# A change to a kernel

A Trainium2 kernel in raw Bass. Each change is traced through the code before it is run; then its result is given, and at the end why.

## The inputs

From the reference program:

~~~python
D_MODEL = 1024
BATCH = 1
SEQ = 512
DEPTH = 1
HEAD_DIM = 64
DIFF_HEADS = 4
DIFF_VDIM = 2 * HEAD_DIM
DIFF_WIDTH = DIFF_HEADS * DIFF_VDIM
DIL_HEADS = 4
DIL_WIDTH = DIL_HEADS * HEAD_DIM
DIL_WINDOWS = (128, 512, 2048)
DIL_DILATIONS = (1, 4, 16)
DIL_NKEYS = DIL_WINDOWS[0] // DIL_DILATIONS[0] + 1
MEM_HEADS = 4
MEM_WIDTH = MEM_HEADS * HEAD_DIM
N_MEM = 256
D_MIX = DIFF_WIDTH + DIL_WIDTH + MEM_WIDTH
C_DIFF_Q = 0
C_DIFF_K = C_DIFF_Q + DIFF_WIDTH
C_DIFF_V = C_DIFF_K + DIFF_WIDTH
C_DIL_Q = C_DIFF_V + DIFF_WIDTH
C_DIL_K = C_DIL_Q + DIL_WIDTH
C_DIL_V = C_DIL_K + DIL_WIDTH
C_MEM_Q = C_DIL_V + DIL_WIDTH
D_IN = C_MEM_Q + MEM_WIDTH
Q_BLOCK = 128
DIL_Q_BLOCK = 64
N_EXPERTS = 32
TOP_K = 4
D_FF = D_MODEL
SWIGLU_ALPHA = 1.702
SWIGLU_LIMIT = 7.0
MOE_BLOCK = 256
NORM_EPS = 1e-5
kernel_name = "hymba_diff_dilated_mem_moe_block"
_drawn_inputs = setup_inputs
def setup_inputs(seed: int = 0) -> dict:
    key = jax.random.key(seed)
    ks = jax.random.split(key, 18)
    f32 = jnp.float32
    def nrm(k, shape, scale):
        return jax.random.normal(k, shape, f32) * scale
    return {
        "x": nrm(ks[0], (BATCH, SEQ, D_MODEL), 1.0),
        "mem": nrm(ks[1], (BATCH, N_MEM, D_MODEL), 1.0),
        "attn_norm_g": 1.0 + nrm(ks[2], (DEPTH, D_MODEL), 0.02),
        "mem_norm_g": 1.0 + nrm(ks[3], (DEPTH, D_MODEL), 0.02),
        "w_in": nrm(ks[4], (DEPTH, D_MODEL, D_IN), D_MODEL ** -0.5),
        "diff_lambda_qk": nrm(ks[5], (DEPTH, 4, HEAD_DIM), 0.1),
        "diff_subln_g": 1.0 + nrm(ks[6], (DEPTH, DIFF_VDIM), 0.02),
        "w_mem_kv": nrm(ks[7], (DEPTH, D_MODEL, 2 * MEM_WIDTH), D_MODEL ** -0.5),
        "w_out": nrm(ks[8], (DEPTH, D_MIX, D_MODEL), D_MIX ** -0.5),
        "ffn_norm_g": 1.0 + nrm(ks[9], (DEPTH, D_MODEL), 0.02),
        "w_router": nrm(ks[10], (DEPTH, D_MODEL, N_EXPERTS), D_MODEL ** -0.5),
        "b_router": nrm(ks[11], (DEPTH, N_EXPERTS), 0.01),
        "w_gate_up": nrm(ks[12], (DEPTH, N_EXPERTS, D_MODEL, 2 * D_FF), D_MODEL ** -0.5),
        "b_gate_up": nrm(ks[13], (DEPTH, N_EXPERTS, 2 * D_FF), 0.01),
        "w_down": nrm(ks[14], (DEPTH, N_EXPERTS, D_FF, D_MODEL), D_FF ** -0.5),
        "b_down": nrm(ks[15], (DEPTH, N_EXPERTS, D_MODEL), 0.01),
        "final_norm_g": 1.0 + nrm(ks[16], (D_MODEL,), 0.02),
    }
def setup_inputs(seed=0):
    import zlib
    import numpy as np
    out = dict(_drawn_inputs(seed))
    spreads = {}
    factors = {'mem_norm_g': 6.366,
     'b_gate_up': 23.871,
     'b_down': 27.567,
     'final_norm_g': 8.171,
     'diff_lambda_qk': 3.029,
     'diff_subln_g': 6.07,
     'ffn_norm_g': 3.053,
     'b_router': 4.22}
    for name, (base, spread) in spreads.items():
        noise = np.random.default_rng([zlib.crc32(name.encode()), seed]).standard_normal(out[name].shape)
        drawn = base * np.exp(spread * noise) if base else spread * noise
        out[name] = __import__('jax').numpy.asarray(drawn.astype(out[name].dtype))
    for name, factor in factors.items():
        out[name] = (out[name] * factor).astype(out[name].dtype)
    return out
~~~

## The kernel

This version passes the check below. Parts that the changes do not touch are left out, as marked.

~~~python
import math
from contextlib import ExitStack
import numpy as np
import concourse.bass as bass
from concourse import mybir
F32 = mybir.dt.float32
F32R = mybir.dt.float32r
I32 = mybir.dt.int32
U32 = mybir.dt.uint32
ALU = mybir.AluOpType
ACT = mybir.ActivationFunctionType
AX_X = mybir.AxisListType.X
P = 128
D = 1024
KT = D // P
S = 512
NT = S // P
MEM = 256
DH = 64
HEADS = 4
DIL = ((128, 1), (512, 4), (2048, 16))
E = 32
TOPK = 4
FF = 1024
# ... lines 25 to 30 left out
UC = 512
HALF = KT // 2 * UC
# ... lines 33 to 36 left out
C_IDENT, C_TRI, C_ONES, C_IOTA = 0, P, 2 * P, 3 * P
# ... lines 38 to 41 left out
def position_tables():
    p = np.arange(P)[:, None]
    dist = p - (np.arange(S)[None, :] - (S - P))
    slopes = [2.0 ** (-8.0 * (i + 1) / 8) for i in range(8)]
    out = np.full((8, P, S), NEG, np.float32)
    for h in range(HEADS):
# ... lines 48 to 50 left out
        out[HEADS + h] = np.where(count > 0, term, NEG)
    return out.astype(np.float32)
def constants():
# ... lines 54 to 59 left out
    for t in range(NT):
        c[:, C_TOK + t] = t * P + p + 1
    c[:, C_IDLE] = S + p + 1
# ... lines 63 to 78 stand in the diff
    x_rows = x.rearrange("b (t p) d -> p (b t) d", p=P)
    mem_rows = mem.rearrange("b (t p) d -> p (b t) d", p=P)
    out_rows = out.rearrange("b (t p) d -> p (b t) d", p=P)
    h_dram = nc.dram_tensor("normed_rows", (S, D), F32).ap()
# ... lines 83 to 89 stand in the diff
    with ExitStack() as ctx:
        def sb(name, shape, dt):
            return ctx.enter_context(nc.sbuf_tensor(name, shape, dt))
        def sem(name):
            return ctx.enter_context(nc.semaphore(name))
        raw = sb("raw", [P, 6, HALF], F32)
        w_hi = sb("w_hi", [P, 4, HALF], F32R)
        w_lo = sb("w_lo", [P, 4, HALF], F32R)
        R = sb("turned", [P, 2 * KT * S], F32R)
        F = sb("arena", [P, 15360], F32)
        cst = sb("cst", [P, N_CONST], F32)
        gains = sb("gains", [P, 3 * KT + 1], F32)
        stat = sb("stat", [P, 8, 8], F32)
        nrm = sb("nrm", [P, 4, 16], F32)
        lamw = sb("lamw", [P, 8], F32)
        psum = [ctx.enter_context(nc.psum_tensor(f"bank{i}", [P, 512], F32)) for i in range(8)]
        ident = cst[:, C_IDENT:C_IDENT + P]
# ... lines 107 to 111 left out
        act_hi = R[:, 0:KT * S].rearrange("p (k s) -> p k s", k=KT)
        act_lo = R[:, KT * S:].rearrange("p (k s) -> p k s", k=KT)
        xr = F[:, 0:4096].rearrange("p (t d) -> p t d", t=NT)
        mr = F[:, 4096:6144].rearrange("p (t d) -> p t d", t=2)
        junk = F[:, 13312:14336]
        lam_in = F[:, 14336:14592].rearrange("p (a d) -> p a d", a=4)
        gain_rows = F[0:3 * KT + 1, 14592:14592 + P]
        qk = F[:, 0:7168].rearrange("p (i s) -> p i s", i=14)
        dil_v = F[:, 7168:8192].rearrange("p (t n) -> p t n", t=NT)
        mem_v = F[:, 8192:8704].rearrange("p (t n) -> p t n", t=2)
        mem_k = F[:, 8704:9216].rearrange("p (t n) -> p t n", t=2)
        pos = F[:, 9216:13312].rearrange("p (h u) -> p h u", h=8)
# ... lines 124 to 131 stand in the diff
        def small(n):
            at[0] += n
            assert at[0] <= 12288
            return F[:, at[0] - n:at[0]]
# ... lines 136 to 143 left out
        picked_slot = F[:, 9728:10240].rearrange("p (t k e) -> p t k e", t=NT, k=TOPK)
# ... lines 145 to 156 left out
        lane_hot = F[:, 12288:14336].rearrange("p (i s) -> p i s", i=NT * TOPK)
        blk_hot = F[:, 8192:10496].rearrange("p (i j b) -> p i j b", i=NT * TOPK, j=3)
        e_cmp = F[:, 8192:9728].rearrange("p (b e) -> p b e", b=MAX_BLOCKS)
        tabs = F[:, 14336:14336 + 8 * MAX_BLOCKS].rearrange("p (i b) -> p i b", i=8)
        tok_f, gate_t, exp_f, idle_f = (tabs[:, i, :] for i in range(4))
        sum_row_i = tabs[:, 4, :].bitcast(I32)
        tok_i = tabs[:, 5, :].bitcast(I32)
        exp_i = tabs[:, 6, :].bitcast(I32)
# ... lines 165 to 174 stand in the diff
        hx, lx = (R[:, i * D:(i + 1) * D].rearrange("p (k s) -> p k s", k=KT) for i in (0, 1))
        ha, la = (R[:, i * D:(i + 1) * D].rearrange("p (k s) -> p k s", k=KT) for i in (2, 3))
        bias = R[:, 4 * D:7 * D]
        pick = R[:, 7 * D:7 * D + P]
        pick_y = R[:, 7 * D + P:7 * D + 2 * P]
        gains_turned, gains_ready = sem("gains_turned"), sem("gains_ready")
        const_in, gains_in, mem_in, x_in, pos_in, lam_in_s = (
            sem(n) for n in ("const_in", "gains_in", "mem_in", "x_in", "pos_in", "lam_in_s"))
        raw_in = [sem(f"raw_in{i}") for i in range(6)]
        hi_ready, lo_ready, half_used = sem("hi_ready"), sem("lo_ready"), sem("half_used")
        dve_seq = sem("dve_seq")
        squares = sem("squares")
        normed = sem("normed")
        turn_in, turn_hi, turn_lo = sem("turn_in"), sem("turn_hi"), sem("turn_lo")
        proj_in, proj_out = sem("proj_in"), sem("proj_out")
# ... lines 190 to 197 stand in the diff
        ht_in, ht_out, lg_in, lg_out = sem("ht_in"), sem("ht_out"), sem("lg_in"), sem("lg_out")
        top_ready, gates_e = sem("top_ready"), sem("gates_e")
        gather_go, scatter_go = sem("gather_go"), sem("scatter_go")
        chosen_ready, rank_in, hot_ready, tab_in, tab_ready = (
            sem(n) for n in ("chosen_ready", "rank_in", "hot_ready", "tab_in", "tab_ready"))
        bias_in_s, bias_ready = sem("bias_in_s"), sem("bias_ready")
        idx_ready, h_in, y_sent, x1_sent = (sem(n) for n in ("idx_ready", "h_in", "y_sent", "x1_sent"))
        xtp_done, xhi_ready, xlo_ready = sem("xtp_done"), sem("xhi_ready"), sem("xlo_ready")
        atp_done, ahi_ready, alo_ready = sem("atp_done"), sem("ahi_ready"), sem("alo_ready")
        pick_ready, pick_y_ready, ybias_done = sem("pick_ready"), sem("pick_y_ready"), sem("ybias_done")
        gu_done, gu_free, gate_ready, sig_ready, prod_ready, act_ready = (
            sem(n) for n in ("gu_done", "gu_free", "gate_ready", "sig_ready", "prod_ready", "act_ready"))
        y_free = sem("y_free")
        gf_in, fin_in, fin_out = sem("gf_in"), [sem(f"fin_in{t}") for t in range(NT)], sem("fin_out")
        out_sent = sem("out_sent")
        tasks = attention_tasks()
        real = {t: i for i, t in enumerate(t for t in tasks if t and t[0] != "mix")}
        turned = {t: i for i, t in enumerate(t for t in tasks if t)}
        by_turn = list(turned)
# ... lines 217 to 224 stand in the diff
            return t is not None and t[0] != "mix"
        def n_keys(t):
            return MEM if t[0] == "mem" else P * (t[2] + 1)
# ... lines 228 to 251 stand in the diff
                eng.wait_ge(half_used, 2 * TILES[n][0] + 2)
            else:
                eng.wait_ge(proj_in, sum(not t[5] for t in TILES[:n + 1]))
# ... lines 255 to 260 left out
        def _(sp):
            sp.dma_start(mr, mem_rows).then_inc(mem_in, 16)
            sp.dma_start(cst[:, :], const).then_inc(const_in, 16)
            for i, g in enumerate((attn_norm_g, mem_norm_g, ffn_norm_g)):
                sp.dma_start(gain_rows[i * KT:(i + 1) * KT, :], g.rearrange("o (k p) -> (o k) p", p=P)).then_inc(gains_in, 16)
            sp.dma_start(gain_rows[3 * KT:, :], diff_subln_g).then_inc(gains_in, 16)
            def first_phase(half):
                u, k0 = half // 2, half % 2 * (KT // 2)
                sp.dma_start(raw[:, half % 4, :].rearrange("p (k n) -> p k n", k=KT // 2),
                             phase_a[u][:, k0:k0 + KT // 2, :]).then_inc(raw_in[half % 4], 16)
            first_phase(0)
            first_phase(1)
            sp.dma_start(xr, x_rows).then_inc(x_in, 16)
            for half in range(2, 2 * PHASE_A_UNITS):
                if half >= 4:
                    sp.wait_ge(lo_ready, half - 3)
# ... lines 277 to 284 stand in the diff
                        sp.wait_ge(lo_ready, 11 + 2 * m + h if b is None else b * 12 + (11 + 2 * m + h))
                    sp.dma_start(raw[:, raw_slot(m, h), :].rearrange("p (k n) -> p k n", k=KT // 2),
                                 gu_dram[bass.ds(e, 1), :, h * (KT // 2):(h + 1) * (KT // 2), c * UC:(c + 1) * UC]
                                 .rearrange("e p k n -> p (e k) n")).then_inc(raw_in[raw_slot(m, h)], 16)
            def down(e, c, m, b=None):
                for h in range(2):
                    sp.wait_ge(lo_ready, 11 + 2 * m + h if b is None else b * 12 + (11 + 2 * m + h))
                    k0 = c * (KT // 2) + h * (KT // 4)
                    sp.dma_start(raw[:, raw_slot(m, h), :].rearrange("p (k n) -> p k n", k=KT // 4),
                                 dn_dram[bass.ds(e, 1), :, k0:k0 + KT // 4, :]
                                 .rearrange("e p k n -> p (e k) n")).then_inc(raw_in[raw_slot(m, h)], 16)
            sp.wait_ge(lo_ready, 14)
            gate_up(0, 0, 0)
            sp.wait_ge(lo_ready, 16)
            gate_up(0, 1, 1)
            sp.wait_ge(mix_lo, 2 * NT)
# ... lines 301 to 307 stand in the diff
            gate_up(0, 3, 3)
            sp.wait_ge(tab_ready, 1)
            loops = sp.value_load(loops_i[0:1, :], min_val=E - 1, max_val=MAX_LOOPS)
            gate_up(sp.value_load(exp_i[0:1, 1:2], min_val=0, max_val=E - 1), 0, 4)
            down(0, 0, 5)
            with sp.Fori(1, loops) as b:
                before, e, after = (sp.value_load(exp_i[0:1, bass.ds(b + i, 1)], min_val=0, max_val=E - 1)
# ... lines 315 to 318 left out
                down(before, 1, 3, b)
                gate_up(after, 0, 4, b)
                down(e, 0, 5, b)
            before = sp.value_load(exp_i[0:1, bass.ds(loops - 1, 1)], min_val=0, max_val=E - 1)
            e = sp.value_load(exp_i[0:1, bass.ds(loops, 1)], min_val=0, max_val=E - 1)
            gate_up(e, 1, 0, loops)
            gate_up(e, 2, 1, loops)
            gate_up(e, 3, 2, loops)
            down(before, 1, 3, loops)
            down(e, 0, 4, loops)
# ... lines 329 to 338 stand in the diff
        def _(pool):
            pool.dma_start(lam_in, diff_lambda_qk.to_broadcast([P, 4, DH])).then_inc(lam_in_s, 16)
            pool.wait_ge(exp_done, NR)
            pool.dma_start(w_rt, w_router[0].rearrange("(k p) e -> p k e", p=P)).then_inc(router_in, 16)
            pool.dma_start(br_row, b_router).then_inc(router_in, 16)
            pool.wait_ge(normed, 6 + NT)
# ... lines 345 to 354 stand in the diff
                n = n if isinstance(n, int) else pool.snap(n)
                pool.tensor_copy(idx_gather, tok_i[:, column]).then_inc(idx_ready, 1)
                pool.wait_ge(idx_ready, n)
                pool.sem_inc(gather_go, 1)
                pool.indirect_dma_start(h_row, None, h_dram,
# ... lines 360 to 364 left out
            def scatter(b, n_idx):
                copied, rows, sent = pool.snap(n_idx), pool.snap(b + 2), pool.snap(b * 16 + 16)
                pool.wait_ge(y_sent, sent)
                pool.tensor_copy(idx_scatter, sum_row_i[:, bass.ds(b, 1)]).then_inc(idx_ready, 1)
                pool.wait_ge(idx_ready, copied)
                pool.wait_ge(y_free, rows)
                pool.sem_inc(scatter_go, 1)
                pool.indirect_dma_start(sum_dram, bass.IndirectOffsetOnAxis(idx_scatter, 0),
                                        y_row, None, compute_op=ALU.add).then_inc(y_sent, 16)
# ... lines 374 to 379 left out
            pool.wait_ge(y_sent, loops * 16 + 32)
            pool.wait_ge(h_in, loops * 16 + 32)
        @block.scalar
        def _(a):
            def hi(half, slot, raw_ap, raw_sem, value):
                a.wait_ge(raw_sem, value)
                if not isinstance(half, int) or half >= 4:
                    a.wait_ge(half_used, half - 3)
                a.activation(w_hi[:, slot, :], raw_ap, ACT.Copy).then_inc(hi_ready, 1)
            def hi_a(half):
                hi(half, half % 4, raw[:, half % 4, :], raw_in[half % 4], 16 * (half // 4 + 1))
            def hi_m(m, h, b=None):
                half = 16 + 2 * m + h
# ... lines 393 to 395 left out
            def mean_square(src, col):
                a.activation(junk, src, ACT.Square, scale=1.0 / math.sqrt(D),
                             accum_out=nrm[:, 0, col:col + 1]).then_inc(squares, 1)
# ... lines 399 to 404 left out
            hi_a(1)
# ... lines 406 to 411 left out
            a.wait_ge(normed, 2)
            for t in range(NT):
                a.wait_ge(squares, 2 + t)
                mean_square(xr[:, t, :], t)
            a.wait_ge(lam_dots, 1)
            a.activation(lamw[:, 2:4], lamw[:, 0:2], ACT.Exp).then_inc(lam_exp, 1)
            hi_a(2)
            hi_a(3)
            def proj_evac(n, dst, width):
                wait_tile(a, n)
                a.activation(dst, psum[proj_bank(n)][:, 0:width], ACT.Copy).then_inc(proj_out, 1)
            for j in range(2):
                proj_evac(j, mem_k[:, j, :], MEM)
            for t in range(2):
                proj_evac(2 + t, mem_v[:, t, :], MEM)
            for k in range(KT):
# ... lines 428 to 441 stand in the diff
                    proj_evac(DONE[i], *dsts[DONE[i] - 4])
                if i in SPLIT:
                    hi_a(SPLIT[i])
                t = task(i - LAG_T)
                if t is not None:
                    ti = turned[t]
                    a.wait_ge(pt_in, ti + 1)
                    if t[0] == "mix":
                        src = psum[4 + ti % 2][:, :].rearrange("p (k s) -> p k s", k=4)
                        dst = act_hi[:, 4 * t[1]:4 * t[1] + 4, t[2] * P:(t[2] + 1) * P]
                        a.activation(dst, src, ACT.Copy,
                                     scale=g_mix if t[1] == 0 else 1.0).then_inc(pt_out, 1)
                    else:
                        r = real[t]
                        if r >= 2:
                            a.wait_ge(pv_done, r - 1)
                        n = n_keys(t)
                        a.activation(pt[:, r % 2, 0:n], psum[4 + ti % 2][:, 0:n], ACT.Copy).then_inc(pt_out, 1)
                t = task(i)
                if is_real(t):
                    r = real[t]
                    st = stat[:, r % 8, :]
                    n = n_keys(t)
                    a.wait_ge(max_done, r + 1)
                    if t[0] == "mem":
                        if r >= 2:
                            a.wait_ge(pt_in, turned_index(r - 2) + 1)
                        a.activation(probs[:, r % 2, 0, 0:n], psum[2 * (r % 2)][:, 0:n], ACT.Exp,
                                     bias=st[:, 2:3], scale=SCALE, accum_out=st[:, 4:5]).then_inc(exp_done, 1)
                    else:
                        branches = 2 if t[0] == "diff" else 1
                        for j in range(branches):
                            ins = a.activation(probs[:, r % 2, j, 0:n], probs[:, r % 2, j, 0:n], ACT.Exp,
                                               bias=st[:, 2 + j:3 + j], accum_out=st[:, 4 + j:5 + j])
                        ins.then_inc(exp_done, 1)
# ... lines 477 to 483 stand in the diff
                    a.wait_ge(ht_in, i + 1)
                    if t >= 2:
# ... lines 486 to 508 left out
            def y_out(used, column, sent):
                a.wait_ge(half_used, used)
                a.wait_ge(y_sent, sent)
# ... lines 512 to 580 left out
            turn_act(1, b * 2 + 2)
            hi_m(5, 1, b)
            y_out(b * 12 + (16 + 2 * 5 + 2), bass.ds(b, 1), b * 16 + 16)
# ... lines 584 to 590 stand in the diff
            def link(ins):
# ... lines 592 to 599 stand in the diff
                for _ in range(3):
                    link(v.scalar_tensor_tensor(out=t1, in0=y, scalar=-0.5, in1=y, op0=ALU.mult, op1=ALU.mult))
                    link(v.tensor_tensor(t2, t1, ms, ALU.mult))
                    link(v.scalar_tensor_tensor(out=y, in0=t2, scalar=1.5, in1=y, op0=ALU.add, op1=ALU.mult))
            def lo(half, slot, raw_ap):
                v.wait_ge(hi_ready, half + 1)
                v.tensor_tensor(w_lo[:, slot, :], raw_ap, w_hi[:, slot, :].bitcast(F32),
                                ALU.subtract).then_inc(lo_ready, 1)
            def lo_a(half):
                lo(half, half % 4, raw[:, half % 4, :])
            def lo_m(m, h, b=None):
                half = 16 + 2 * m + h
                lo(half if b is None else b * 12 + half, half % 4, raw[:, raw_slot(m, h), :])
            v.wait_ge(gains_turned, 1)
            link(v.tensor_copy(gains[:, :], psum[0][:, 0:3 * KT + 1]))
            v.tensor_scalar(g_mix, g_mix, 1.0 - LAM_INIT, None, ALU.mult).then_inc(gains_ready, 1)
            v.wait_ge(gains_ready, 1)
            v.wait_ge(squares, 2)
            rsqrt(2)
            for t in range(2):
                v.tensor_scalar(mr[:, t, :], mr[:, t, :], nrm[:, 1, t:t + 1], None, ALU.mult).then_inc(normed, 1)
            lo_a(0)
            lo_a(1)
            for k in range(KT):
                v.wait_ge(turn_hi, k + 1)
                v.scalar_tensor_tensor(out=act_lo[:, k, 0:MEM], in0=psum[k][:, 0:MEM], scalar=g_mem[:, k:k + 1],
                                       in1=act_hi[:, k, 0:MEM].bitcast(F32), op0=ALU.mult,
                                       op1=ALU.subtract).then_inc(turn_lo, 1)
            v.wait_ge(lam_in_s, 16)
            for j in range(2):
                link(v.tensor_tensor_reduce(lam_in[:, 2 * j, :], lam_in[:, 2 * j, :], lam_in[:, 2 * j + 1, :],
                                            1.0, 0.0, ALU.mult, ALU.add, lamw[:, j:j + 1]))
            v.tensor_copy(lamw[:, 6:8], lamw[:, 0:2]).then_inc(lam_dots, 1)
            v.wait_ge(squares, 2 + NT)
            rsqrt(NT)
            for t in range(NT):
                v.tensor_scalar(xr[:, t, :], xr[:, t, :], nrm[:, 1, t:t + 1], None, ALU.mult).then_inc(normed, 1)
# ... lines 637 to 640 left out
            link(v.tensor_scalar(lamw[:, 5:6], lamw[:, 4:5], LAM_INIT, None, ALU.subtract))
            for k in range(KT):
                v.wait_ge(turn_hi, KT + k + 1)
# ... lines 644 to 650 stand in the diff
                r = real[t]
                st = stat[:, r % 8, :]
                n = n_keys(t)
                v.wait_ge(sc_ready, r + 1)
                if t[0] == "mem":
                    link(v.tensor_reduce(st[:, 0:1], psum[2 * (r % 2)][:, 0:n], AX_X, ALU.max))
                    v.tensor_scalar(st[:, 2:3], st[:, 0:1], -SCALE, None, ALU.mult).then_inc(max_done, 1)
                    return
                if r >= 2:
                    v.wait_ge(pt_in, turned_index(r - 2) + 1)
                branches = 2 if t[0] == "diff" else 1
                table = t[1] if t[0] == "diff" else HEADS + t[1]
                for j in range(branches):
                    link(v.tensor_tensor_reduce(probs[:, r % 2, j, 0:n], psum[2 * (r % 2) + j][:, 0:n],
                                                pos[:, table, S - n:S], SCALE, NEG, ALU.add, ALU.max,
                                                st[:, j:j + 1]))
                v.tensor_scalar(st[:, 2:2 + branches], st[:, 0:branches], -1.0, None,
                                ALU.mult).then_inc(max_done, 1)
            def combine(t):
                r = real[t]
                st = stat[:, r % 8, :]
                n = n_keys(t)
                v.wait_ge(exp_done, r + 1)
                if t[0] != "diff":
# ... lines 675 to 677 left out
                link(v.tensor_scalar(st[:, 7:8], st[:, 7:8], lamw[:, 5:6], None, ALU.mult))
                p1, p2 = probs[:, r % 2, 0, 0:n], probs[:, r % 2, 1, 0:n]
                link(v.tensor_scalar(p1, p1, st[:, 6:7], None, ALU.mult))
                v.scalar_tensor_tensor(out=p1, in0=p2, scalar=st[:, 7:8], in1=p1, op0=ALU.mult,
                                       op1=ALU.add).then_inc(prob_ready, 1)
            mixes = [0]
            def finish(t):
                if t[0] == "mix":
                    ti = turned[t]
                    mixes[0] += 1
                    v.wait_ge(pt_out, ti + 1)
                    src = psum[4 + ti % 2][:, :].rearrange("p (k s) -> p k s", k=4)
                    part = (slice(None), slice(4 * t[1], 4 * t[1] + 4), slice(t[2] * P, (t[2] + 1) * P))
                    v.scalar_tensor_tensor(out=act_lo[part], in0=src, scalar=g_mix if t[1] == 0 else 1.0,
                                           in1=act_hi[part].bitcast(F32), op0=ALU.mult,
                                           op1=ALU.subtract).then_inc(mix_lo, 1)
                    return
                kind, h, qb = t
                r = real[t]
# ... lines 697 to 726 stand in the diff
                    add_residual(DONE[i])
                if is_real(task(i)):
                    soft(task(i))
                if is_real(task(i - 1)):
                    combine(task(i - 1))
                if task(i - LAG_V) is not None:
                    finish(task(i - LAG_V))
                if i in SPLIT:
                    lo_a(SPLIT[i])
            v.wait_ge(router_in, 32)
            v.tensor_tensor(w_rt, w_rt, g_ffn.unsqueeze(2).to_broadcast([P, KT, E]), ALU.mult).then_inc(router_g, 1)
# ... lines 738 to 744 stand in the diff
                link(v.max(top[:, t, :], lg[:, t, :]))
                link(v.max_index(top_i[:, t, :], top[:, t, :], lg[:, t, :]))
                if t < NT - 1:
                    lo_m(t // 2, t % 2)
            v.tensor_scalar(ntop, top[:, :, 0], -1.0, None, ALU.mult).then_inc(top_ready, 1)
            link(v.tensor_copy(top_f, top_i))
            link(v.tensor_tensor(picked, iota[:, 0:E].unsqueeze(1).unsqueeze(1).to_broadcast([P, NT, TOPK, E]),
                                 top_f[:, :, 0:TOPK].unsqueeze(3).to_broadcast([P, NT, TOPK, E]), ALU.is_equal))
            link(v.tensor_tensor(chosen, picked[:, :, 0, :], picked[:, :, 1, :], ALU.add))
            link(v.tensor_tensor(chosen, chosen, picked[:, :, 2, :], ALU.add))
            v.tensor_tensor(chosen, chosen, picked[:, :, 3, :], ALU.add).then_inc(chosen_ready, 1)
# ... lines 756 to 759 left out
            link(v.tensor_scalar(n_blk, count, float(P), 1.0, ALU.is_gt, ALU.add))
            for j in (2, 3):
                link(v.scalar_tensor_tensor(out=n_blk, in0=count, scalar=float(P * j), in1=n_blk,
                                            op0=ALU.is_gt, op1=ALU.add))
# ... lines 764 to 809 left out
            v.wait_ge(bias_in_s, 64)
# ... lines 811 to 839 left out
            def clamp(c, n):
# ... lines 841 to 846 left out
                v.scalar_tensor_tensor(out=prod_c[:, c % 2, :], in0=up_c[:, c % 2, :], scalar=1.0,
                                       in1=gate_c[:, c % 2, :], op0=ALU.add, op1=ALU.mult).then_inc(prod_ready, 1)
            def activate(c, n):
                v.wait_ge(sig_ready, n)
                v.wait_ge(prod_ready, n)
                v.tensor_tensor(act[:, c * 256:(c + 1) * 256], prod_c[:, c % 2, :], sig_c[:, c % 2, :],
                                ALU.mult).then_inc(act_ready, 1)
# ... lines 854 to 933 left out
            turn_act(1, b * 2 + 2)
            lo_m(5, 1, b)
            v.wait_ge(gf_in, 16)
# ... lines 937 to 943 stand in the diff
            def three(bank, a, b, first=False, last=False):
                pe.matmul(bank, a[0], b[0], start=first, stop=False)
                pe.matmul(bank, a[0], b[1], start=False, stop=False)
                return pe.matmul(bank, a[1], b[0], start=False, stop=last)
            def w_part(slot, c0, c1):
                return w_hi[:, slot, c0:c1], w_lo[:, slot, c0:c1]
            def project(n, part=None):
                u, width, turned_out, c0, s0, is_last = TILES[n]
                bank = psum[proj_bank(n)][:, 0:width]
                for k in range(KT) if part is None else range(part * (KT // 2), (part + 1) * (KT // 2)):
                    half = 2 * u + k // 4
                    at0 = k % 4 * UC + c0
                    if k % 4 == 0:
                        pe.wait_ge(lo_ready, half + 1)
                    if turned_out:
                        ins = three(bank, w_part(half % 4, at0, at0 + P),
                                    (act_hi[:, k, s0:s0 + width], act_lo[:, k, s0:s0 + width]), k == 0, k == KT - 1)
                    else:
                        ins = three(bank, (act_hi[:, k, s0:s0 + P], act_lo[:, k, s0:s0 + P]),
                                    w_part(half % 4, at0, at0 + width), k == 0, k == KT - 1)
                    if is_last and k == 3:
                        ins.then_inc(half_used, 1)
                if part != 0:
                    ins.then_inc(half_used if is_last else proj_in, 1)
            def fill(n, part):
                if part != 1:
                    if n < N_IN:
                        pe.wait_ge(proj_out, n)
                    else:
                        pe.wait_ge(mix_lo, NT + (n - N_IN) // 2 + 1)
                        if proj_bank(n) == 0:
                            pe.wait_ge(exp_done, NR)
                        elif n == N_IN:
                            pe.wait_ge(proj_out, n)
                        else:
                            pe.wait_ge(wo_done, n - N_IN)
# ... lines 980 to 982 left out
            pe.transpose(psum[0][:, 0:3 * KT + 1], gain_rows, ident[0:3 * KT + 1, 0:3 * KT + 1]).then_inc(gains_turned, 1)
            pe.wait_ge(gains_ready, 1)
            pe.wait_ge(normed, 2)
            for k in range(KT):
                for t in range(2):
                    ins = pe.transpose(psum[k][:, t * P:(t + 1) * P], mr[:, t, k * P:(k + 1) * P], ident)
# ... lines 989 to 992 left out
            pe.wait_ge(normed, 6)
            pe.wait_ge(proj_out, 4)
            for k in range(KT):
                for t in range(NT):
                    ins = pe.transpose(psum[k][:, t * P:(t + 1) * P], xr[:, t, k * P:(k + 1) * P], ident)
                ins.then_inc(turn_in, 1)
            pe.wait_ge(turn_lo, 2 * KT)
            for n in range(4, N_DENSE):
                if n >= 8:
                    pe.wait_ge(proj_out, n - 3)
                project(n)
            pe.wait_ge(proj_out, N_DENSE)
            for i in range(ALL_STEPS):
                t = task(i)
# ... lines 1007 to 1017 stand in the diff
                            rows = slice(j * DH, (j + 1) * DH)
                            ins = pe.matmul(psum[2 * (r % 2) + j][:, 0:n], qk[rows, h, q0:q0 + P],
                                            qk[rows, 4 + h, 0:n], start=True, stop=True)
                    else:
                        rows = slice(h % 2 * DH, (h % 2 + 1) * DH)
                        q_tile, keys = (8, qk[rows, 10 + h // 2, 0:n]) if kind == "dil" \
                            else (12, mem_k[rows, h // 2, :])
                        ins = pe.matmul(psum[2 * (r % 2)][:, 0:n], qk[rows, q_tile + h // 2, q0:q0 + P], keys,
# ... lines 1026 to 1029 left out
                t = task(i - LAG_T)
                if t is not None:
                    ti = turned[t]
# ... lines 1033 to 1047 stand in the diff
                        for kb in range(n_keys(t) // P):
                            ins = pe.transpose(psum[4 + ti % 2][:, kb * P:(kb + 1) * P],
                                               probs[:, r % 2, 0, kb * P:(kb + 1) * P], ident)
                    ins.then_inc(pt_in, 1)
                t = task(i - LAG_V)
                if is_real(t):
# ... lines 1054 to 1061 stand in the diff
                                  "dil": dil_v[:, kb, h * DH:(h + 1) * DH],
                                  "mem": mem_v[:, kb % 2, h * DH:(h + 1) * DH]}[kind]
                        ins = pe.matmul(psum[out_bank(r)][:, 0:P if kind == "diff" else DH],
                                        pt[:, r % 2, kb * P:(kb + 1) * P], values,
                                        start=kb == 0, stop=kb == nb - 1)
                    ins.then_inc(pv_done, 1)
            pe.wait_ge(exp_done, NR)
            pe.wait_ge(out_done, NR)
            pe.wait_ge(router_in, 32)
            pe.wait_ge(router_g, 1)
            for t in range(NT):
                pe.wait_ge(normed, 6 + t + 1)
                for q in range(2):
# ... lines 1075 to 1077 left out
                    for k in range(4):
                        ins = pe.transpose(psum[i % 4][:, k * P:(k + 1) * P],
                                           xn[:, t, (4 * q + k) * P:(4 * q + k + 1) * P], ident)
# ... lines 1081 to 1101 left out
            def half_in(m, h, b):
                half = 16 + 2 * m + h
                pe.wait_ge(lo_ready, half + 1 if b is None else b * 12 + (half + 1))
                return half % 4
            def gate_up(m, c, b, n_free, rows=None, n_pick=None, turns=None):
                pe.wait_ge(gu_free, n_free)
                for h in range(2):
                    slot = half_in(m, h, b)
                    if rows is not None:
                        pe.wait_ge(xlo_ready, rows[h])
# ... lines 1112 to 1128 left out
            def turn_acts(q, n):
                pe.wait_ge(act_ready, n)
                for k in range(4):
                    c0 = (4 * q + k) * P
# ... lines 1133 to 1141 left out
            def down(m, u, b, n_act, turn=None):
                pe.wait_ge(alo_ready, n_act)
                for h in range(2):
                    slot = half_in(m, h, b)
                    for kk in range(2):
                        k = 4 * u + 2 * h + kk
                        for c in range(2):
                            at0 = kk * D + c * 512
# ... lines 1150 to 1202 left out
~~~

## The check

Each version is built for the chip and then run in the instruction-level simulator with its race detector on. The run must end, and the outputs must be finite and agree with the reference within bounds. A version can fail by a data race, a semaphore race, a deadlock, NaN or inf, wrong values, a read of memory that it has not written, or a refusal by the build. The simulator fills memory that was never written with NaN and refuses most reads of bytes that still belong to an earlier tile.

## Change 1, to the kernel above

~~~diff
--- before.py
+++ after.py
@@ -63,16 +63,14 @@
     c[:, C_ROWMOD] = np.where(p < 2 * E, p % E, -1)
     return c
 def attention_tasks():
-    tasks = [("diff", h, qb) for qb in range(NT) for h in range(HEADS)]
-    late = []
-    for qb in range(NT):
-        heads = [(kind, h, qb) for kind in ("dil", "mem") for h in range(HEADS)]
-        if qb == 0:
-            tasks += heads[:2] + [("mix", 0, t) for t in range(NT)] + heads[2:]
-        else:
-            tasks += heads[:1] + late + heads[1:]
-        late = [("mix", 1, qb)]
-    return tasks + [None] + late
+    short = [[(kind, h, qb) for kind in ("dil", "mem") for h in range(HEADS)] for qb in range(NT)]
+    diff = [[("diff", h, qb) for h in range(HEADS)] for qb in range(NT)]
+    tasks = short[0] + short[1] + short[2]
+    tasks += short[3][:2] + [("mix", 1, 0)] + short[3][2:5] + [("mix", 1, 1)] + short[3][5:]
+    tasks += diff[0][:2] + [("mix", 1, 2)] + diff[0][2:] + diff[1][:2] + [("mix", 1, 3), ("mix", 0, 0)] + diff[1][2:]
+    for qb in (2, 3):
+        tasks += diff[qb][:2] + [("mix", 0, qb - 1)] + diff[qb][2:]
+    return tasks + [None, ("mix", 0, NT - 1)]
 def hymba_layer(nc, x, mem, attn_norm_g, mem_norm_g, w_in, diff_lambda_qk, diff_subln_g, w_mem_kv,
                 w_out, ffn_norm_g, w_router, b_router, w_gate_up, b_gate_up, w_down, b_down,
                 final_norm_g, const, postab, out):
@@ -83,7 +81,7 @@
     sum_dram = nc.dram_tensor("sum_rows", (ROWS, D), F32).ap()
     def weight_columns(w, c):
         return w.rearrange("(k p) n -> p k n", p=P)[:, :, c * UC:(c + 1) * UC]
-    phase_a = [weight_columns(w_mem_kv[0], 0)] + [weight_columns(w_in[0], c) for c in range(5)] \
+    phase_a = [weight_columns(w_mem_kv[0], 0)] + [weight_columns(w_in[0], c) for c in (3, 4, 0, 1, 2)] \
         + [weight_columns(w_out[0], c) for c in range(2)]
     gu_dram = w_gate_up[0].rearrange("e (k p) n -> e p k n", p=P)
     dn_dram = w_down[0].rearrange("e (k p) n -> e p k n", p=P)
@@ -124,8 +122,8 @@
         probs = F[:, 13312:15360].rearrange("p (i j s) -> p i j s", i=2, j=2)
         diff_v = raw[:, 4, :].rearrange("p (t n) -> p t n", t=NT)
         pt = raw[:, 5, 0:1024].rearrange("p (i s) -> p i s", i=2)
-        mix = raw[:, 5, 1024:2048].rearrange("p (i n) -> p i n", i=2)
-        xn = F[:, 4096:8192].rearrange("p (t d) -> p t d", t=NT)
+        xn = F[:, 0:4096].rearrange("p (t d) -> p t d", t=NT)
+        xr2 = F[:, 4096:8192].rearrange("p (t d) -> p t d", t=NT)
         hT = F[:, 8192:10240].rearrange("p (i k s) -> p i k s", i=2, k=KT)
         w_rt = F[:, 10240:10496].rearrange("p (k e) -> p k e", k=KT)
         at = [10496]
@@ -165,10 +163,10 @@
         loops_i = tabs[:, 7, 0:1].bitcast(I32)
         idx_gather = F[:, 15000:15001].bitcast(I32)
         idx_scatter = F[:, 15001:15002].bitcast(I32)
-        bias_in = F[0:2 * E, 0:3 * FF]
-        h_row = F[:, 4096:5120]
-        act = F[:, 5120:6144]
-        y_row = F[:, 6144:7168]
+        bias_in = F[0:2 * E, 4096:4096 + 3 * FF]
+        h_row = F[:, 0:1024]
+        act = F[:, 1024:2048]
+        y_row = F[:, 2048:3072]
         gate_c, up_c, prod_c, sig_c = (F[:, 7168 + 512 * i:7680 + 512 * i].rearrange("p (i n) -> p i n", i=2)
                                        for i in range(4))
         g_final = F[:, 9728:10752]
@@ -190,8 +188,8 @@
         lam_dots, lam_exp, lam_ready = sem("lam_dots"), sem("lam_exp"), sem("lam_ready")
         sc_ready, max_done, exp_done, prob_ready = (
             sem(n) for n in ("sc_ready", "max_done", "exp_done", "prob_ready"))
-        pt_in, pt_out, mix_lo, pv_done, out_done = (
-            sem(n) for n in ("pt_in", "pt_out", "mix_lo", "pv_done", "out_done"))
+        pt_in, pt_out, mix_lo, pv_done, out_done, rows_normed = (
+            sem(n) for n in ("pt_in", "pt_out", "mix_lo", "pv_done", "out_done", "rows_normed"))
         x_again, wo_done, x1_ready = sem("x_again"), sem("wo_done"), sem("x1_ready")
         rows_out = sem("rows_out")
         router_in, router_g = sem("router_in"), sem("router_g")
@@ -217,8 +215,12 @@
         NR, NTURN = len(real), len(turned)
         LAG_T, LAG_V = 2, 3
         STEPS = len(tasks) + LAG_V
+        N_SHORT = 2 * HEADS * NT
+        LAST_BANK1 = N_SHORT - 5
         def out_bank(r):
-            return 1 if r > HEADS * NT and r % 2 else 6
+            return 1 if r <= LAST_BANK1 and r % 2 else 6
+        def out_bank_before(r):
+            return max((q for q in range(r) if out_bank(q) == out_bank(r)), default=None)
         def task(i):
             return tasks[i] if 0 <= i < len(tasks) else None
         def is_real(t):
@@ -228,24 +230,30 @@
         def turned_index(r):
             return turned[list(real)[r]]
         TILES = [(0, MEM, True, 0, 0), (0, MEM, True, P, 0), (0, MEM, False, MEM, 0), (0, MEM, False, MEM, P)]
-        for u in (1, 2, 3, 4):
-            TILES += [(u, 512, False, 0, t * P) if u == 3 else (u, S, True, t * P, 0) for t in range(NT)]
-        TILES += [(5, 256, False, 0, t * P) for t in range(NT)] + [(5, S, True, 256 + j * P, 0) for j in range(2)]
+        TILES += [(1, S, True, j * P, 0) for j in range(4)]
+        N_DENSE = len(TILES)
+        TILES += [(2, 256, False, 0, 0)] + [(2, S, True, 256 + j * P, 0) for j in range(2)]
+        TILES += [(2, 256, False, 0, t * P) for t in range(1, NT)]
+        TILES += [(u, S, True, h * P, 0) for u in (3, 4) for h in range(HEADS)]
+        TILES += [(5, 512, False, 0, t * P) for t in range(NT)]
         N_IN = len(TILES)
-        N_DENSE = 16
+        DIL_V, MEM_Q, DIFF_K, DIFF_V = (8, 11, 12, 13), (9, 10), (18, 19, 20, 21), (22, 23, 24, 25)
         TILES += [(u, 512, False, 0, t * P) for t in range(NT) for u in (6, 7)]
         TILES = [t + (all(other[0] != t[0] for other in TILES[n + 1:]),) for n, t in enumerate(TILES)]
         def proj_bank(n):
             return n % 4 if n < N_DENSE else 0 if n == len(TILES) - 1 else 7
         FILL, at_step = {}, 0
+        V_STEPS = [24, 25, 27, 29, 32, 34, 37, 39]
         for n in range(N_DENSE, len(TILES)):
             if n >= N_IN:
-                at_step = max(at_step, tasks.index(("mix", 1, (n - N_IN) // 2)) + LAG_V + 1)
+                at_step = max(at_step, tasks.index(("mix", 0, (n - N_IN) // 2)) + LAG_V + 1)
             for part in ((None,) if TILES[n][1] == 256 else (0, 1)):
+                if n in DIFF_V:
+                    at_step = V_STEPS[2 * (n - DIFF_V[0]) + part]
                 FILL[at_step] = (n, part)
                 at_step += 1
         DONE = {i + 1: n for i, (n, part) in FILL.items() if part != 0}
-        SPLIT = {1: 10, 3: 11, 9: 12, 11: 13, 17: 14, 19: 15}
+        SPLIT = {1: 6, 3: 7, 9: 8, 11: 9, 17: 10, 19: 11, 26: 12, 28: 13, 41: 14, 43: 15}
         ALL_STEPS = max(STEPS, max(DONE) + 1)
         def wait_tile(eng, n):
             if TILES[n][5]:
@@ -277,8 +285,8 @@
                 first_phase(half)
                 if half == 3:
                     sp.dma_start(pos, postab.rearrange("h p u -> p h u")).then_inc(pos_in, 16)
-            sp.wait_ge(pt_in, turned[("mix", 0, NT - 1)] + 1)
-            sp.dma_start(xr, x_rows).then_inc(x_again, 16)
+            sp.wait_ge(pt_in, turned[("mix", 1, NT - 1)] + 1)
+            sp.dma_start(xr2, x_rows).then_inc(x_again, 16)
             def gate_up(e, c, m, b=None):
                 for h in range(2):
                     if b is not None or 2 * m + h >= 6:
@@ -301,7 +309,7 @@
             sp.wait_ge(pv_done, NR)
             gate_up(0, 2, 2)
             sp.wait_ge(wo_done, 2 * NT)
-            sp.dma_start(sum_dram[0:S, :].rearrange("(t p) d -> p t d", p=P), xr).then_inc(x1_sent, 16)
+            sp.dma_start(sum_dram[0:S, :].rearrange("(t p) d -> p t d", p=P), xr2).then_inc(x1_sent, 16)
             for t in range(NT):
                 sp.wait_ge(normed, 6 + t + 1)
                 sp.dma_start(h_dram[t * P:(t + 1) * P, :], xn[:, t, :]).then_inc(rows_out, 16)
@@ -329,10 +337,10 @@
             down(e, 1, 5, loops)
             sp.wait_ge(y_sent, loops * 16 + 32)
             for t in range(NT):
-                sp.dma_start(xr[:, t, :], sum_dram[t * P:(t + 1) * P, :]).then_inc(fin_in[t], 16)
+                sp.dma_start(xr2[:, t, :], sum_dram[t * P:(t + 1) * P, :]).then_inc(fin_in[t], 16)
             for t in range(NT):
                 sp.wait_ge(fin_out, t + 1)
-                sp.dma_start(out_rows[:, t, :], xr[:, t, :]).then_inc(out_sent, 16)
+                sp.dma_start(out_rows[:, t, :], xr2[:, t, :]).then_inc(out_sent, 16)
             sp.wait_ge(rows_out, 16 * NT)
             sp.wait_ge(out_sent, 16 * NT)
         @block.gpsimd
@@ -345,10 +353,11 @@
             pool.wait_ge(x1_sent, 16)
             pool.dma_start(sum_dram[S:ROWS, :], xn[:, 0, :]).then_inc(y_sent, 16)
             for i in range(2):
-                pool.dma_start(F[i * E:(i + 1) * E, 0:2 * FF], b_gate_up[0]).then_inc(bias_in_s, 16)
-                pool.dma_start(F[i * E:(i + 1) * E, 2 * FF:3 * FF], b_down[0]).then_inc(bias_in_s, 16)
+                pool.dma_start(bias_in[i * E:(i + 1) * E, 0:2 * FF], b_gate_up[0]).then_inc(bias_in_s, 16)
+                pool.dma_start(bias_in[i * E:(i + 1) * E, 2 * FF:3 * FF], b_down[0]).then_inc(bias_in_s, 16)
             pool.wait_ge(tab_ready, 1)
             pool.wait_ge(rows_out, 16 * NT)
+            pool.wait_ge(y_sent, 16)
             pool.dma_start(g_final, final_norm_g.unsqueeze(0).to_broadcast([P, D])).then_inc(gf_in, 16)
             loops = pool.value_load(loops_i[0:1, :], min_val=E - 1, max_val=MAX_LOOPS)
             def gather(column, n):
@@ -428,14 +437,13 @@
                 a.wait_ge(turn_in, KT + k + 1)
                 a.activation(act_hi[:, k, :], psum[k][:, :], ACT.Copy,
                              scale=g_attn[:, k:k + 1]).then_inc(turn_hi, 1)
-            n = 4
-            dsts = [(qk[:, i, :], S) for i in range(8)] + [(diff_v[:, t, :], 512) for t in range(NT)]
-            dsts += [(qk[:, 8 + i, :], S) for i in range(4)]
-            dsts += [(dil_v[:, t, :], 256) for t in range(NT)] + [(qk[:, 12 + i, :], S) for i in range(2)]
+            dsts = [(qk[:, 8 + i, :], S) for i in range(4)]
+            dsts += [(dil_v[:, 0, :], 256)] + [(qk[:, 12 + i, :], S) for i in range(2)]
+            dsts += [(dil_v[:, t, :], 256) for t in range(1, NT)]
+            dsts += [(qk[:, i, :], S) for i in range(8)] + [(diff_v[:, t, :], 512) for t in range(NT)]
+            hi_a(4)
+            hi_a(5)
             for n in range(4, N_DENSE):
-                if n % 4 == 0:
-                    hi_a(n // 2 + 2)
-                    hi_a(n // 2 + 3)
                 proj_evac(n, *dsts[n - 4])
             for i in range(STEPS):
                 if DONE.get(i, N_IN) < N_IN:
@@ -477,7 +485,7 @@
             for t in range(NT):
                 a.wait_ge(wo_done, 2 * t + 2)
                 a.wait_ge(squares, 6 + t)
-                mean_square(xr[:, t, :], t)
+                mean_square(xr2[:, t, :], t)
             for t in range(NT):
                 for q in range(2):
                     i = 2 * t + q
@@ -584,7 +592,7 @@
             for t in range(NT):
                 a.wait_ge(fin_in[t], 16)
                 a.wait_ge(squares, 10 + t)
-                mean_square(xr[:, t, :], t)
+                mean_square(xr2[:, t, :], t)
         @block.vector
         def _(v):
             seq = [0]
@@ -592,8 +600,8 @@
                 seq[0] += 1
                 ins.then_inc(dve_seq, 1)
                 v.wait_ge(dve_seq, seq[0])
-            def rsqrt(n):
-                ms, y, t1, t2 = (nrm[:, i, 0:n] for i in range(4))
+            def rsqrt(n, c0=0):
+                ms, y, t1, t2 = (nrm[:, i, c0:c0 + n] for i in range(4))
                 link(v.tensor_scalar(ms, ms, EPS, None, ALU.add))
                 link(v.tensor_scalar(t1.bitcast(I32), ms.bitcast(I32), 1, None, ALU.arith_shift_right))
                 link(v.tensor_scalar(y.bitcast(I32), t1.bitcast(I32), -1, 0x5F3759DF, ALU.mult, ALU.add))
@@ -644,7 +652,7 @@
                 v.scalar_tensor_tensor(out=act_lo[:, k, :], in0=psum[k][:, :], scalar=g_attn[:, k:k + 1],
                                        in1=act_hi[:, k, :].bitcast(F32), op0=ALU.mult,
                                        op1=ALU.subtract).then_inc(turn_lo, 1)
-            for half in range(4, 10):
+            for half in range(4, 6):
                 lo_a(half)
             v.wait_ge(pos_in, 16)
             def soft(t):
@@ -697,30 +705,28 @@
                 o = psum[out_bank(r)]
                 v.wait_ge(pv_done, r + 1)
                 if kind != "diff":
-                    if qb >= 2 and (kind, h) == ("dil", 0):
-                        v.wait_ge(pt_in, turned[("mix", 1, qb - 2)] + 1)
-                    at0 = 256 * (kind == "mem") + h * DH
-                    v.tensor_scalar(mix[:, qb % 2, at0:at0 + DH], o[:, 0:DH], stat[:, r % 8, 6:7], None,
-                                    ALU.mult).then_inc(out_done, 1)
+                    at0 = qb * P + h % 2 * DH
+                    v.tensor_scalar(qk[:, (8 if kind == "dil" else 12) + h // 2, at0:at0 + DH], o[:, 0:DH],
+                                    stat[:, r % 8, 6:7], None, ALU.mult).then_inc(out_done, 1)
                     return
                 mine = qk[:, h, qb * P:(qb + 1) * P]
+                col = qb * HEADS + h
                 link(v.tensor_copy(mine, o[:, 0:P]))
-                ins = v.tensor_tensor_reduce(o[:, P:2 * P], mine, mine, 1.0 / P, 0.0, ALU.mult, ALU.add,
-                                             nrm[:, 0, h * NT + qb:h * NT + qb + 1])
-                if (h, qb) != (HEADS - 1, NT - 1):
-                    ins.then_inc(out_done, 1)
+                v.tensor_tensor_reduce(o[:, P:2 * P], mine, mine, 1.0 / P, 0.0, ALU.mult, ALU.add,
+                                       nrm[:, 0, col:col + 1]).then_inc(out_done, 1)
+                if h != HEADS - 1:
                     return
-                link(ins)
-                rsqrt(HEADS * NT)
-                rows = qk[:, 0:HEADS, :].rearrange("p h (q d) -> p (h q) d", q=NT)
-                v.tensor_tensor(rows, rows, nrm[:, 1, :].unsqueeze(2).to_broadcast([P, HEADS * NT, P]),
-                                ALU.mult).then_inc(out_done, 1)
+                v.wait_ge(out_done, r + 1)
+                rsqrt(HEADS, qb * HEADS)
+                rows = qk[:, 0:HEADS, qb * P:(qb + 1) * P]
+                v.tensor_tensor(rows, rows, nrm[:, 1, qb * HEADS:(qb + 1) * HEADS].unsqueeze(2)
+                                .to_broadcast([P, HEADS, P]), ALU.mult).then_inc(rows_normed, 1)
             def add_residual(n):
                 if n == N_IN:
                     v.wait_ge(x_again, 16)
                 wait_tile(v, n)
                 c, t = (n - N_IN) % 2, (n - N_IN) // 2
-                half_row = xr[:, t, c * 512:(c + 1) * 512]
+                half_row = xr2[:, t, c * 512:(c + 1) * 512]
                 v.tensor_tensor(half_row, psum[proj_bank(n)][:, :], half_row, ALU.add).then_inc(wo_done, 1)
             for i in range(ALL_STEPS):
                 if DONE.get(i, 0) >= N_IN:
@@ -738,7 +744,7 @@
             v.wait_ge(squares, 6 + NT)
             rsqrt(NT)
             for t in range(NT):
-                v.tensor_scalar(xn[:, t, :], xr[:, t, :], nrm[:, 1, t:t + 1], None, ALU.mult).then_inc(normed, 1)
+                v.tensor_scalar(xn[:, t, :], xr2[:, t, :], nrm[:, 1, t:t + 1], None, ALU.mult).then_inc(normed, 1)
             for t in range(NT):
                 v.wait_ge(lg_in, t + 1)
                 link(v.tensor_copy(lg[:, t, :], psum[4 + t][:, 0:E]))
@@ -937,7 +943,7 @@
             v.wait_ge(squares, 10 + NT)
             rsqrt(NT)
             for t in range(NT):
-                v.scalar_tensor_tensor(out=xr[:, t, :], in0=xr[:, t, :], scalar=nrm[:, 1, t:t + 1], in1=g_final,
+                v.scalar_tensor_tensor(out=xr2[:, t, :], in0=xr2[:, t, :], scalar=nrm[:, 1, t:t + 1], in1=g_final,
                                        op0=ALU.mult, op1=ALU.mult).then_inc(fin_out, 1)
         @block.tensor
         def _(pe):
@@ -1007,11 +1013,13 @@
                 if is_real(t):
                     kind, h, qb = t
                     r = real[t]
-                    if r == HEADS * NT:
-                        pe.wait_ge(proj_out, N_IN)
+                    if qb == 0 and kind != "dil":
+                        pe.wait_ge(proj_out, (MEM_Q[h // 2] if kind == "mem" else DIFF_K[h]) + 1)
                     n = n_keys(t)
                     if r >= 2:
                         pe.wait_ge(exp_done, r - 1)
+                    if r == N_SHORT:
+                        pe.wait_ge(out_done, LAST_BANK1 + 1)
                     q0 = qb * P
                     if kind == "diff":
                         for j in range(2):
@@ -1033,15 +1041,17 @@
                     if ti >= 2:
                         before = by_turn[ti - 2]
                         if before[0] == "mix":
-                            pe.wait_ge(mix_lo, NT * before[1] + before[2] + 1)
+                            pe.wait_ge(mix_lo, NT * (1 - before[1]) + before[2] + 1)
                         else:
                             pe.wait_ge(pt_out, ti - 1)
                     if t[0] == "mix":
-                        last_head = ("diff", HEADS - 1, NT - 1) if t[1] == 0 else ("mem", HEADS - 1, t[2])
-                        pe.wait_ge(out_done, real[last_head] + 1)
-                        for k in range(4):
-                            rows = mix[:, t[2] % 2, k * P:(k + 1) * P] if t[1] else qk[:, k, t[2] * P:(t[2] + 1) * P]
-                            ins = pe.transpose(psum[4 + ti % 2][:, k * P:(k + 1) * P], rows, ident)
+                        if t[1]:
+                            pe.wait_ge(out_done, real[("mem", HEADS - 1, t[2])] + 1)
+                        else:
+                            pe.wait_ge(rows_normed, t[2] + 1)
+                        for k, i_qk in enumerate((8, 9, 12, 13) if t[1] else range(HEADS)):
+                            ins = pe.transpose(psum[4 + ti % 2][:, k * P:(k + 1) * P],
+                                               qk[:, i_qk, t[2] * P:(t[2] + 1) * P], ident)
                     else:
                         r = real[t]
                         pe.wait_ge(prob_ready, r + 1)
@@ -1054,8 +1064,10 @@
                     kind, h, qb = t
                     r = real[t]
                     pe.wait_ge(pt_out, turned[t] + 1)
-                    if r >= 1:
-                        pe.wait_ge(out_done, r if r <= HEADS * NT else r - 1)
+                    if out_bank_before(r) is not None:
+                        pe.wait_ge(out_done, out_bank_before(r) + 1)
+                    if h == 0 and kind != "mem":
+                        pe.wait_ge(proj_out, (DIL_V if kind == "dil" else DIFF_V)[qb] + 1)
                     nb = n_keys(t) // P
                     for kb in range(nb):
                         values = {"diff": diff_v[:, kb, h * P:(h + 1) * P],
~~~

### Trace

1. Hunks in order.
- `attention_tasks`: dil/mem first, diff after, mixes interleaved.
- `phase_a`: w_in columns 3,4,0,1,2.
- `mix` buffer dropped; `xn` = F[0:4096], new `xr2` = F[4096:8192].
- `bias_in`, `h_row`, `act`, `y_row` swap halves of the arena.
- New semaphore `rows_normed`; `out_bank`, `out_bank_before`.
- TILES, N_DENSE 8, FILL, `V_STEPS`, SPLIT.
- sync and gpsimd: xr2 in place of xr, added `y_sent` wait.
- scalar: new dsts, `hi_a(4)`, `hi_a(5)` before the dense tiles.
- vector: `rsqrt(n, c0)`, lo range(4,6), outputs into qk tiles 8, 9, 12, 13, normalisation per qb.
- tensor: new waits on proj_out, out_done, rows_normed, mix_lo.

2. Task indices. short[0..2] take 0-23. dil0, dil1 of qb 3 are 24, 25; mix(1,0) 26; dil2, dil3, mem0 27-29; mix(1,1) 30; mem1-3 31-33. diff qb 0 is 34, 35, then mix(1,2) 36, then 37, 38. diff qb 1 is 39, 40, mix(1,3) 41, mix(0,0) 42, then 43, 44. Next 45, 46, mix(0,1) 47, 48, 49; 50, 51, mix(0,2) 52, 53, 54; None 55; mix(0,3) 56. NR=48, STEPS=60.

3. Tiles. 0-3 mem, 4-7 unit 1 (w_in 1536-2047, dil q and k), 8 dil_v0, 9-10 mem q, 11-13 dil_v1-3, 14-21 diff q and k, 22-25 diff v, N_IN=26. These match DIL_V, MEM_Q, DIFF_K, DIFF_V. The dsts by n-4: qk 8-11, dil_v0, qk 12-13, dil_v1-3, qk 0-7, diff_v. Columns and destinations agree with C_DIL_Q=1536, C_DIL_V=2048, C_MEM_Q=2304.

4. FILL. n=8 at 0; 9 at 1,2; 10 at 3,4; 11-13 at 5,6,7; 14-21 at 8-23; 22 at 24,25; 23 at 27,29; 24 at 32,34; 25 at 37,39; 26 at 46,47; 27 at 48,49; 28 at 51,52; 29 at 53,54; 30 at 56,57; 31 at 58,59; 32 at 60,61; 33 at 62,63. No key collides; ALL_STEPS=65.

5. Are weight slots released in time? hi waits `half_used >= half-3`. Half 6 at step 1 needs 3, given by n=7. Half 8 at 9 needs 5, from n=13 at step 7. Half 10 at 17 needs 7, from n=17 at 14. Half 12 at 26 needs 9, step 22. Half 14 at 41 needs 11, step 37; half 15 at 43 needs 12, step 39. Consumers come later: unit 3 at 8, unit 4 at 16, unit 5 at 24, unit 6 at 46, unit 7 at 48. SP for half 15 needs lo_ready 12, given at step 19. There is no cycle.

6. Does a mix overwrite act_hi while diff_v is still being projected from it? mix(1,0) writes k 4-7, columns 0-127, after its pt_in at PE step 28; n=22, the reader of those columns, ended at 25. mix(1,1): step 32 against n=23 at 29. mix(1,2): 38 against 34. mix(1,3): 43 against 39. Units 3 and 4 read all columns but end at 23. The Trainium skill's TensorE page says MATMULs start and complete in program order, so `a.wait_ge(pt_in, ti + 1)` closes it; act_lo follows pt_out.

7. Outputs written over queries. Head 0 writes tile 8, columns qb*P..+63, on all partitions, while head 1's query lies in partitions 64-127 of the same columns. The finish waits `pv_done >= r+1`; PV of r is issued three steps after its scores. Head 1's scores come at most two steps later: mem0 at 29, mem1 at 31, PV of mem0 at 32. It is ordered. Keys in tiles 10, 11 are not written. The mix reads 8, 9, 12, 13 as k 4-7, the order of D_MIX.

8. PSUM. Dil/mem scores use banks 0 and 2 only, so bank 1 is free for odd r up to 27. The first diff, r=32, takes banks 0 and 1 after `out_done >= 28`. PV of r=28 waits 27 (bank 6, r=26); r=29 waits 29. PV of r=1 into bank 1 comes after proj_out 8. Bank 7 carries fills under `proj_out >= n` or `wo_done`; n=33 in bank 0 waits exp_done 48.

9. Projection waits. mem h=0 at step 4 needs proj_out 10, evacuated at ACT step 3; h=2 at 6 needs 11, ACT step 5. dil PV qb=1 at PE step 11 needs 12, ACT step 6. diff scores at 34 need 19; PV at 37 needs 23, evacuated at 26; qb=3 needs 26, evacuated at 40. The fill at step 6 waits for ACT's evacuation opening its step 6, whose step 5 needs only PE step 5. Nothing waits forward.

10. Transposes. Bank reuse after a mix waits `NT*(1-before[1])+before[2]+1`: mix(1,3) gives 4, mix(0,0) gives 5, the actual completion order. ti=43 at PE step 45 needs DVE's finish at step 44. mix(0,0) at PE 44 needs rows_normed 1, produced at DVE step 41; mix(0,3) at 58 needs the finish at 57. The output fill waits mix_lo 5 for t=0, covering all of mix(1,*) and mix(0,0).

11. Per-qb normalisation. Every finish of a task that is not a mix increments out_done once, so `v.wait_ge(out_done, r + 1)` covers the four reductions before rsqrt reads nrm columns qb*4..+3. The links order the chain; the VectorE page says same-engine program order is not enough for a read after write, and this wait meets it. The product shape [P,4,128] matches the broadcast. The columns normalised are no longer read as queries.

12. xr2 reload over qk 8-13 and dil_v. SP waits pt_in 42, mix(1,3)'s transpose, itself behind out_done 32; PV of dil/mem precedes it on PE. add_residual waits x_again.

13. xn over qk 0-7. DVE writes xn after squares 10, hence after all wo_done, hence after the last mix transpose. bias_in overwrites xr2 after x1_sent and normed 10. h_row overwrites xn[:,0]; the sum_dram pad DMA that reads it is closed by `pool.wait_ge(y_sent, 16)`, and SP's store of it to h_dram by rows_out.

14. gate_c and up_c (7168-8191) now lie on xr2's last row. The first writes come after `bias_in_s` 64, itself after x1_sent. The final reload waits all y_sent, which follows the last block's activations. Reads of bias_in also precede. h_row, act and y_row keep their old offsets relative to xn.

15. Left-out lines (136-143, 145-156, 756-759, 764-809) could place a routing buffer in 3072-4095; they are not printed. Neither `mix` nor `n = 4` is used in printed lines any more.

16. No fault emerges from the printed lines. The riskiest new access is the mix write into act_hi during diff_v projection, closed by in-order PE completion and `a.wait_ge(pt_in, ti + 1)`. A pass is expected.

Verdict before the run: it passes the check (chance of passing: 88 in 100).

### Result

The version passed the check. It also gave the right result on a Trainium2 chip.

## Why change 1 passed

A near version failed with a data race:

~~~text
RaceCondition: Single-core race (core 0)
WRITE(arena) without proper synchronization with prior op READ(arena) that updates y_sent to 16, but this WRITE only waited on y_sent >= 0. Both are SDMA packets (numbered per (queue, engine) ring, over the whole run, in the order their producers registered them): prior is packets on SWDGE queue 0 (qPoolDynamic) engines 0,1,2,3,4,5,6,7,8,9,10,11,12,13,14,15 (#3 on engine 0); current is packets on SWDGE queue 0 (qPoolDynamic) engines 0,1,2,3,4,5,6,7,8,9,10,11,12,13,14,15 (#4 on engine 0): the two DMAs spray these bytes over their engines differently (or the simulator does not know which engine  [cut]
[cut]
~~~

From that version to this one:

~~~diff
--- before.py
+++ after.py
@@ -354,6 +354,6 @@
             pool.dma_start(sum_dram[S:ROWS, :], xn[:, 0, :]).then_inc(y_sent, 16)
             for i in range(2):
-                pool.dma_start(F[i * E:(i + 1) * E, 0:2 * FF], b_gate_up[0]).then_inc(bias_in_s, 16)
-                pool.dma_start(F[i * E:(i + 1) * E, 2 * FF:3 * FF], b_down[0]).then_inc(bias_in_s, 16)
+                pool.dma_start(bias_in[i * E:(i + 1) * E, 0:2 * FF], b_gate_up[0]).then_inc(bias_in_s, 16)
+                pool.dma_start(bias_in[i * E:(i + 1) * E, 2 * FF:3 * FF], b_down[0]).then_inc(bias_in_s, 16)
             pool.wait_ge(tab_ready, 1)
             pool.wait_ge(rows_out, 16 * NT)
~~~

The riskiest place is the arena half that `xn` and `xr2` exchanged. On the Pool queue, `sum_dram[S:ROWS, :]` is filled from `xn[:, 0, :]`, now `F[:, 0:1024]`, and the bias loads follow with no `y_sent` wait between. The DMA page says one queue does not order two DMAs.

The near version still wrote `F[i * E:(i + 1) * E, 0:2 * FF]`, columns 0 to 2047, under that pending read. This fits the message: WRITE(arena) against READ(arena) that brings `y_sent` to 16, with only `y_sent >= 0` waited. The message does not name the lines, but the first DMA that raises `y_sent` is the pad copy, and the next DMA on that queue is the first bias load; the two lines that differ are the bias loads. Before the change `xn` began at 4096, so the same literal slices were disjoint.

Here the loads use `bias_in`, columns 4096 to 7167, over `xr2`. Its readers have finished: `pool.wait_ge(x1_sent, 16)` covers the copy to `sum_dram`, and `pool.wait_ge(normed, 6 + NT)` covers Vector's last read, itself after `squares` reached 10. The later overwrite of `xn[:, 0, :]` by `h_row` is held by the new `pool.wait_ge(y_sent, 16)` and by `rows_out`.

The trace in hindsight. The forecast was right. Step 13 decided it: it put `bias_in` after `x1_sent` and `normed` 10, and closed the pad copy against `h_row` with the `y_sent` wait. It did not say that the bias loads must no longer hit columns 0 to 2047, which the near version shows. Step 16 ranked the `act_hi` write as riskiest; that access is ordered too. Recounted: task positions, fills to step 63, `half_used` needs 3, 5, 7, 9, 11, 12, and `mix_lo` 4 and 5 all hold. Step 14's order of activations before the final reload and step 15's doubt about columns 3072 to 4095 rested on left-out lines; the pass shows no such fault in the simulator, and the chip run gave right values.

To carry over. When a change swaps the homes of two buffers in one arena, look for DMAs that address the arena by literal columns instead of by name. Check each against pending reads at the new home, since one queue does not order two DMAs that spray the shared bytes over their engines differently.
